# A change to a kernel

A Trainium2 kernel in raw Bass for eight cores. Each change is traced through the code before it is run; then its result is given, and at the end why.

## The inputs

From the reference program:

~~~python
D_MODEL = 1024
BATCH = 32
SEQ = 2048
DEPTH = 2
HEAD_DIM = 64
A_HEADS = 6
A_KV_HEADS = 2
B_HEADS = 6
B_KV_HEADS = 2
C_HEADS = 4
C_Q_RANK = 256
C_KV_RANK = 128
C_NOPE_DIM = 64
C_ROPE_DIM = 32
C_V_DIM = 64
C_QK_DIM = C_NOPE_DIM + C_ROPE_DIM
D_FF = 2816
GRID_W = 64
Q_BLOCK = 128
WINDOW = 128
NUM_BUCKETS = 32
MAX_DISTANCE = 128
ROPE_THETA = 10000.0
ADA_CHUNKS = 9
EPS = 1e-6
NEG_INF = -1e30
A_Q_W = A_HEADS * HEAD_DIM
A_KV_W = A_KV_HEADS * HEAD_DIM
B_Q_W = B_HEADS * HEAD_DIM
B_KV_W = B_KV_HEADS * HEAD_DIM
IN_SIZES = (A_Q_W, A_KV_W, A_KV_W, B_Q_W, B_KV_W, B_KV_W,
            C_Q_RANK, C_KV_RANK, C_ROPE_DIM, D_MODEL, D_MODEL, D_MODEL)
IN_COLS = (A_Q_W + 2 * A_KV_W + B_Q_W + 2 * B_KV_W
           + C_Q_RANK + C_KV_RANK + C_ROPE_DIM + 3 * D_MODEL)
kernel_name = 'hybrid_gated_mixer_encoder'
def setup_inputs(seed: int = 0) -> dict:
    key = jax.random.key(seed)
    ks = jax.random.split(key, 32)
    L, D = DEPTH, D_MODEL
    def nrm(k, shape, scale):
        return jax.random.normal(k, shape, jnp.float32) * scale
    def gain(k, shape):
        return 1.0 + 0.05 * jax.random.normal(k, shape, jnp.float32)
    return {
        'x': nrm(ks[0], (BATCH, SEQ, D), 1.0),
        'c': nrm(ks[1], (BATCH, D), 1.0),
        'ada_w': nrm(ks[2], (L, D, ADA_CHUNKS * D), 0.5 * D ** -0.5),
        'ada_b': nrm(ks[3], (L, ADA_CHUNKS * D), 0.02),
        'norm_ffn1': gain(ks[4], (L, D)),
        'ffn1_w_gu': nrm(ks[5], (L, D, 2 * D_FF), D ** -0.5),
        'ffn1_w_down': nrm(ks[6], (L, D_FF, D), D_FF ** -0.5),
        'norm_mix': gain(ks[7], (L, D)),
        'w_in': nrm(ks[8], (L, D, IN_COLS), D ** -0.5),
        'a_q_norm': gain(ks[9], (L, HEAD_DIM)),
        'a_k_norm': gain(ks[10], (L, HEAD_DIM)),
        'b_sink': nrm(ks[11], (L, B_HEADS), 1.0),
        'rel_bias': nrm(ks[12], (NUM_BUCKETS, B_HEADS), 0.5),
        'c_q_lat_norm': gain(ks[13], (L, C_Q_RANK)),
        'c_w_q_up': nrm(ks[14], (L, C_Q_RANK, C_HEADS * C_QK_DIM), C_Q_RANK ** -0.5),
        'c_kv_lat_norm': gain(ks[15], (L, C_KV_RANK)),
        'c_w_kv_up': nrm(ks[16], (L, C_KV_RANK, C_HEADS * (C_NOPE_DIM + C_V_DIM)), C_KV_RANK ** -0.5),
        'w_br_a': nrm(ks[17], (L, A_Q_W, D), A_Q_W ** -0.5),
        'w_br_b': nrm(ks[18], (L, B_Q_W, D), B_Q_W ** -0.5),
        'w_br_c': nrm(ks[19], (L, C_HEADS * C_V_DIM, D), (C_HEADS * C_V_DIM) ** -0.5),
        'w_out': nrm(ks[20], (L, D, D), D ** -0.5),
        'norm_ffn2': gain(ks[21], (L, D)),
        'ffn2_w_gu': nrm(ks[22], (L, D, 2 * D_FF), D ** -0.5),
        'ffn2_w_down': nrm(ks[23], (L, D_FF, D), D_FF ** -0.5),
        'final_norm': gain(ks[24], (D,)),
    }
~~~

## The kernel

This version passes the check below. Parts that the changes do not touch are left out, as marked.

~~~python
import collections
import numpy as np
import concourse.bass as bass
import concourse.mybir as mybir
from concourse.bass_utils import run_bass_kernel_spmd
F32 = mybir.dt.float32
BF16 = mybir.dt.bfloat16
AF = mybir.ActivationFunctionType
ALU = mybir.AluOpType
D = 1024
S = 2048
KC = 8
FF = 2816
FC = 22
TT = 512
NT = 4
L = 2
EPS = 1e-6
IN_COLS = 4768
NCORES = 8
class Res:
    __slots__ = ("name", "lw", "rd")
    def __init__(self, name):
        self.name = name
        self.lw = None
        self.rd = {}
class Chan:
    def __init__(self, name):
        self.name = name
        self.n = 0
        self.sem = None
class Prog:
    ENG = ("pe", "act", "dve", "pool", "sp")
    def __init__(self, nc, serialize=False):
        self.nc = nc
        self.ops = []
        self.serialize = serialize
        self.eng = {"pe": nc.tensor, "act": nc.scalar, "dve": nc.vector,
                    "pool": nc.gpsimd, "sp": nc.sync}
        self.chans = []
        self.nact = 0
    def chan(self, name):
        c = Chan(name)
        self.chans.append(c)
        return c
    def op(self, eng, fn, reads=(), writes=(), chan=None):
        idx = len(self.ops)
        if eng == "act":
            self.nact += 1
        deps = set()
        rkey = ("c", id(chan)) if chan is not None else eng
        for r in reads:
            if r.lw is not None:
                deps.add((r.lw, True))
        for w in writes:
            if w.lw is not None:
                pw = self.ops[w.lw]
                if not (chan is not None and pw["chan"] is chan and pw["eng"] == eng):
                    deps.add((w.lw, False))
            for k, i in w.rd.items():
                deps.add((i, False))
        if self.serialize and idx > 0:
            deps.add((idx - 1, True))
        for r in reads:
            r.rd[rkey] = idx
        for w in writes:
            w.lw = idx
            w.rd = {}
        ordn = None
        if chan is not None:
            chan.n += 1
            ordn = chan.n
        self.ops.append(dict(eng=eng, fn=fn, deps=deps, chan=chan, ordn=ordn, sig=False))
        return idx
    def emit(self, final_chans=()):
# ... lines 76 to 89 left out
        sem = {e: nc.alloc_semaphore("s_" + e) for e in ("pe", "act", "dve", "pool")}
        for c in self.chans:
            c.sem = nc.alloc_semaphore("c_" + c.name)
# ... lines 93 to 96 left out
        for i, o in enumerate(ops):
            e = o["eng"]
            E = self.eng[e]
# ... lines 100 to 123 left out
        for c in final_chans:
            nc.sync.wait_ge(c.sem, 16 * c.n)
        self.stats = dict(n_ops=len(ops), n_wait=nwait, cnt=dict(cnt))
        return self.stats
def fm(v):
    v = np.asarray(v, np.float32)
    return np.ascontiguousarray(v.reshape(-1, 128).T)
SM = {}
# ... lines 132 to 140 left out
CF_COLS = 1536
SM_COLS = _o
def pack_smalls(inp):
    sm = np.zeros((128, SM_COLS), np.float32)
    def put(key, arr):
        o, w = SM[key]
        assert arr.shape == (128, w), (key, arr.shape)
        sm[:, o:o + w] = arr
    for l in range(L):
# ... lines 150 to 153 left out
        put(("aqn", l), np.tile(np.asarray(inp["a_q_norm"][l], np.float32), 2).reshape(128, 1))
        put(("akn", l), np.tile(np.asarray(inp["a_k_norm"][l], np.float32), 2).reshape(128, 1))
# ... lines 156 to 162 left out
HD = 64
A_SCALE = HD ** -0.5
C_SCALE = 96 ** -0.5
JOB_W = {"gu": 2048, "dn": 1408, "mg0": 2048, "mg1": 2048, "wo": 2048, "kv1": 2048, "kv2": 2048, "kv3": 1792,
         "q1": 2048, "q2": 2048, "q3": 2048, "q4": 2048, "q5": 768}
JOB_N = {"gu": 2 * FC, "dn": 2 * KC * 2, "mg0": KC, "mg1": KC, "wo": 4, "kv1": 1, "kv2": 1, "kv3": 1,
         "q1": 1, "q2": 1, "q3": 1, "q4": 1, "q5": 1}
NCAST = 4
CAST_AHEAD = 4
class Pool:
    def __init__(self, name, bufs):
        self.free = collections.deque((b, Res("%s%d" % (name, i))) for i, b in enumerate(bufs))
    def alloc(self):
        return self.free.popleft()
    def release(self, item):
        self.free.append(item)
class Ring:
    def __init__(self, prog, name, slots, plan, load):
        self.slots = [(s, Res("%s%d" % (name, i)), prog.chan("%s%d" % (name, i))) for i, s in enumerate(slots)]
        self.plan = plan
        self.log = []
        self.load = load
        self.n = [0, 0]
        self.d = [0, 0]
        self.pair = False
        self.rel = 0
        self.loaded = 0
    def start(self):
        if self.plan:
            for _ in range(min(len(self.slots), len(self.plan))):
                self._next()
    def _next(self):
        if self.loaded < len(self.plan):
            key = self.plan[self.loaded]
            self.load(key, *self.slots[self.loaded % len(self.slots)])
            self.loaded += 1
    def set_pair(self, on):
        if on:
            self.n[1], self.d[1] = self.n[0], self.d[0]
        else:
            assert self.n[0] == self.n[1] and self.d[0] == self.d[1]
        self.pair = on
    def use(self, key, sid=0):
        i = self.n[sid]
        self.n[sid] += 1
        if i == len(self.log):
            self.log.append(key)
        assert self.log[i] == key, (self.log[i], key)
        if self.plan:
            assert self.plan[i] == key and i < self.loaded, (key, i, self.loaded)
        s = self.slots[i % len(self.slots)]
        return s[0], s[1]
    def done(self, sid=0):
        self.d[sid] += 1
        lim = min(self.d) if self.pair else self.d[0]
        while self.rel < lim:
            self.rel += 1
            if self.plan:
                self._next()
class Ctx:
    pass
def build(n_seq=4):
    nc = bass.Bass("TRN2", target_bir_lowering=False)
    D_ = {}
    def din(name, shape):
        D_[name] = nc.dram_tensor(name, shape, F32, kind="ExternalInput").ap()
# ... lines 229 to 235 left out
    WB = {}
    for k, w in JOB_W.items():
        din("w_" + k, [L * JOB_N[k], 128, w])
        WB[k] = nc.dram_tensor("b_" + k, [L * JOB_N[k], 128, w], BF16).ap()
    out_d = nc.dram_tensor("out", [n_seq * NT, 128, KC * TT], F32, kind="ExternalOutput").ap()
    tb_d = nc.dram_tensor("tb_scratch", [6, 512], BF16)
    xs_d = nc.dram_tensor("xs", [2, NT, 128, KC * TT], F32).ap()
    hs_d = nc.dram_tensor("hs", [2, NT, 128, KC * TT], BF16).ap()
    os_d = nc.dram_tensor("os", [2, NT, 128, KC * TT], BF16).ap()
    T = {}
    def sb(name, cols, dt=BF16):
        T[name] = nc.alloc_sbuf_tensor(name + "_sb", [128, cols], dt)
        return T[name]
# ... lines 249 to 267 left out
    MODW = 72 * n_seq
# ... lines 269 to 273 left out
    sb("esink", L * 6, F32)
# ... lines 275 to 283 left out
    banks = [nc.alloc_psum_tensor("bank%d" % i, [128, TT], F32) for i in range(8)]
    plan = None
    for _ in range(2):
        P = Prog(nc)
# ... lines 288 to 290 left out
def program(P, n_seq, D_, WB, T, banks, tb_d, xs_d, hs_d, os_d, out_d, plan):
    MODW = 72 * n_seq
# ... lines 293 to 301 left out
    def issue_cast(key):
        kind, i = key
        ch, cres = cast_ch[cast_state["issued"] % NCAST]
        cast_state["issued"] += 1
        wres[key] = Res("wb")
        P.op("pool", lambda E: E.dma_start(out=WB[kind][i], in_=D_["w_" + kind][i]), reads=[cres, tick], writes=[wres[key], cres], chan=ch)
    def load_job(key, slot, res, ch):
        kind, i = key
        if kind == "ada":
            dst = slot[:, 0:2 * KC * 128].bitcast(F32)
            P.op("sp", lambda E: E.dma_start(out=dst, in_=D_["ada"][i]), writes=[res], chan=ch)
            return
        n = cast_idx[key]
        while cast_state["issued"] < min(n + 1 + CAST_AHEAD, len(cast_order)):
            issue_cast(cast_order[cast_state["issued"]])
        P.op("sp", lambda E: E.dma_start(out=slot[:, 0:JOB_W[kind]], in_=WB[kind][i]), reads=[wres[key]], writes=[res], chan=ch)
# ... lines 318 to 320 left out
    def use(ring, key, sid=0):
        if key[0] != "ada" and key not in cast_seen:
            cast_seen[key] = 1
            new_plan["cast"].append(key)
        if plan and sid == 0 and ring is crng:
            credit[0] += credit[1]
            while credit[0] >= 1.0:
                credit[0] -= 1.0
                if cast_state["issued"] < len(cast_order):
                    issue_cast(cast_order[cast_state["issued"]])
        return ring.use(key, sid)
    PA = Pool("pa", banks[0:5])
    PC = Pool("pc", banks[5:8])
    ct = Pool("ct", [T["ct%d" % i] for i in range(3)])
    at = Pool("at", [T["at%d" % i] for i in range(5)])
    st = Pool("st", [T["st%d" % i] for i in range(6)])
    owner = {}
# ... lines 338 to 341 left out
    def bank(own):
        oth = PC if own is PA else PA
        if solo[0] and (not own.free or len(oth.free) > len(own.free)):
            return oth.alloc()
        return own.alloc()
    def unbank(b):
        owner[id(b[1])].release(b)
    cres = Res("consts")
    mres = Res("mods")
    ebres = Res("EB")
# ... lines 352 to 365 left out
    qCr = [Res("qC%d" % j) for j in range(4)]
    oor = [[Res("oo") for _h in range(2)] for _j in range(KC)]
    xsr = [[[Res("xs%d" % t) for _h in range(2)] for t in range(NT)] for _i in range(2)]
    tabr = [Res("tab%d" % i) for i in range(2)]
# ... lines 370 to 372 left out
    for ci in range(2):
        C = Ctx()
        C.sid = ci
        C.X2 = T["X"][:] if ci == 0 else T["X1"]
        act2 = T["act"][:] if ci == 0 else T["act1"]
        C.X = C.X2.rearrange("p (c t) -> p c t", c=KC)
        C.ACT = act2.rearrange("p (f t) -> p f t", f=FC)
        C.Y2 = act2[:, 0:16 * TT].bitcast(F32)
        C.Y = C.Y2.rearrange("p (c t) -> p c t", c=KC)
        C.xr = [Res("x%d_%d" % (ci, c)) for c in range(KC)]
        C.ar = [Res("act%d_%d" % (ci, f)) for f in range(FC)]
        C.own = PC if ci == 0 else PA
        C.ct = ct if ci == 0 else at
        if ci == 0:
            for f in (17, 19, 21):
# ... lines 388 to 390 left out
        else:
            C.mt = at
        mgv = T["mg"][:].rearrange("p (c t) -> p c t", c=4)
        mgr = [Res("mg%d" % c) for c in range(4)]
# ... lines 395 to 399 left out
        C.oich = P.chan("oin%d" % ci)
        C.O2 = T["Oi"] if ci == 0 else T["Oo"]
        C.O = C.O2[:].rearrange("p (c t) -> p c t", c=KC)
        C.oir = [Res("oi%d_%d" % (ci, c)) for c in range(KC)]
# ... lines 404 to 411 left out
    qC = T["qC"].rearrange("p (c t) -> p c t", c=4)
    Oo = T["Oo"][:].rearrange("p (c t) -> p c t", c=KC)
    smalls, condT, ones, epsb, EB, esink = T["smalls"], T["condT"], T["ones"], T["epsb"], T["EB"], T["esink"]
    RA, BONES = T["cbf"][:, 0:128], T["cbf"][:, 128:256]
    mods = T["mods"]
    tabs = [T["tab%d" % i][:].rearrange("p (a t) -> p a t", a=2) for i in range(2)]
    def smcol(key, c=0, n=1):
        o, _ = SM[key]
        return smalls[:, o + c:o + c + n]
    def pe(fn, ns, reads, writes):
        cost[0] += ns
        tick.lw = P.op("pe", fn, reads=reads, writes=writes)
    NS512 = 216.0
    def init():
        for nm in ("cT", "smalls"):
            P.op("sp", lambda E, nm=nm: E.dma_start(out=T[nm][:], in_=D_[nm]), writes=[cres], chan=constch)
        P.op("dve", lambda E: E.memset(ones[:], 1.0), writes=[cres])
        P.op("dve", lambda E: E.memset(epsb[:], EPS), writes=[cres])
        P.op("act", lambda E: E.activation(out=condT[:], in_=T["cT"][:], func=AF.Silu), reads=[cres], writes=[cres])
    ebst = {}
    kvres = kAr + kBr + [r for h in kCr for r in h] + vABr[0] + vABr[1] + vCr + qAr + qBr + qCr
    def init_a():
        cf = T["Oi"][:, 0:2 * CF_COLS].bitcast(F32)
        cfr = C0.oir
        P.op("sp", lambda E: E.dma_start(out=cf, in_=D_["cf"]), writes=cfr, chan=P.chan("cf"))
        P.op("dve", lambda E: E.tensor_copy(out=RA, in_=cf[:, 0:128]), reads=cfr, writes=[cres])
        P.op("dve", lambda E: E.tensor_copy(out=BONES, in_=cf[:, 256:384]), reads=cfr, writes=[cres])
        jt = at.alloc()
        jrev = jt[0][:, 0:64].bitcast(BF16)
        ebst["jrev"] = (jt, jrev)
        P.op("dve", lambda E: E.tensor_copy(out=jrev, in_=cf[:, 1408:1536]), reads=cfr, writes=[jt[1]])
        for l in range(L):
            P.op("act", lambda E, l=l: E.activation(out=esink[:, l * 6:(l + 1) * 6], in_=smcol(("sink", l), 0, 6), func=AF.Exp),
                 reads=[cres], writes=[cres])
        b = bank(PA)
        pe(lambda E, b=b: E.matmul(b[0][0:6, 0:512], lhsT=smcol(("relb", 0), 0, 6)[0:32, :], rhs=cf[0:32, 384:896], start=True, stop=True),
           0, [cres] + cfr, [b[1]])
        tb = at.alloc()
        P.op("act", lambda E, b=b: E.activation(out=tb[0][0:6, :], in_=b[0][0:6, 0:512], func=AF.Exp), reads=[b[1]], writes=[tb[1]])
        unbank(b)
        tbb = st.alloc()
        P.op("dve", lambda E: E.tensor_tensor(out=tbb[0][0:6, :], in0=tb[0][0:6, :], in1=cf[0:6, 896:1408], op=ALU.mult),
             reads=[tb[1]] + cfr, writes=[tbb[1]])
        at.release(tb)
        ebst["tb"] = Res("tbd")
        P.op("sp", lambda E: E.dma_start(out=tb_d.ap(), in_=tbb[0][0:6, :]), reads=[tbb[1]], writes=[ebst["tb"]], chan=P.chan("ebc"))
        st.release(tbb)
    def init_b():
        ebst["s"] = []
        for h in range(6):
            src = bass.AP(tensor=tb_d, offset=h * 512, ap=[[1, 128], [1, 384]])
            s1 = st.alloc()
            P.op("sp", lambda E, s1=s1, src=src: E.dma_start(out=s1[0][:, 0:384], in_=src), reads=[ebst["tb"]], writes=[s1[1]], chan=P.chan("eb%d" % h))
            ebst["s"].append(s1)
    def init_c():
        jt, jrev = ebst["jrev"]
        for h in range(6):
            s1 = ebst["s"][h]
            b = bank(PA)
            pe(lambda E, b=b, s1=s1: E.matmul(b[0][:, 0:384], lhsT=jrev, rhs=s1[0][:, 0:384], start=True, stop=True),
               0, [s1[1], jt[1]], [b[1]])
            st.release(s1)
            P.op("act", lambda E, b=b, h=h: E.activation(out=EB[:, h * 384:(h + 1) * 384], in_=b[0][:, 0:384], func=AF.Copy),
                 reads=[b[1]], writes=[ebres])
            unbank(b)
        at.release(jt)
    def kv_from_ctx():
        w = C1.xr + C1.ar + kvres
        P.op("dve", lambda E: E.memset(T["kA"][:, 0:2], 0.0), writes=w)
        P.op("pool", lambda E: E.memset(T["vAB"], 1.0), writes=vABr[0] + vABr[1])
        P.op("pool", lambda E: E.memset(T["vC"], 1.0), writes=vCr)
        P.op("dve", lambda E: E.memset(T["kC"], 0.0), writes=[r for h in kCr for r in h])
        P.op("pool", lambda E: E.memset(T["qC"], 0.0), writes=qCr)
    def ctx_from_kv():
        P.op("dve", lambda E: E.memset(T["kA"][:, 0:2], 0.0), writes=C1.xr + C1.ar + C1.oir + kvres + [r for x in oor for r in x])
    def mA(l, m, s, c):
        b = l * MODW + ((3 * m + 1) * 8 + c) * n_seq + s
        return mods[:, b:b + 1]
    def mG(l, m, s, c):
        b = l * MODW + ((3 * m + 2) * 8 + c) * n_seq + s
        return mods[:, b:b + 1]
    def mB(l, m, s, c):
        b = l * MODW + (3 * m * 8 + c) * n_seq + s
        return mods[:, b:b + 1]
    ada_jobs = [(l, m, j) for l in range(L) for m in range(3) for j in range(24)]
    ada_state = dict(n=[0, 0])
    def ada_step(sid=0):
        if ada_state["n"][0] >= len(ada_jobs) and sid == 0 or ada_state["n"][sid] >= len(ada_jobs):
# ... lines 500 to 506 left out
        W = slot[:, 0:2 * KC * 128].bitcast(F32).rearrange("p (k j) -> p k j", k=KC)
        b = bank(PC)
        for k in range(KC):
            pe(lambda E, b=b, W=W, k=k: E.matmul(b[0][:, 0:n_seq], lhsT=W[:, k, :], rhs=condT[:, k * n_seq:(k + 1) * n_seq],
                                                 start=(k == 0), stop=(k == KC - 1)), 0, [res, cres], [b[1]])
        crng.done()
        c0 = l * MODW + (m * 24 + j) * n_seq
        P.op("dve", lambda E: E.tensor_scalar(out=mods[:, c0:c0 + n_seq], in0=b[0][:, 0:n_seq], scalar1=smcol(("adab", l), m * 24 + j), scalar2=None, op0=ALU.add),
             reads=[b[1], cres], writes=[mres])
        unbank(b)
        if j == 23:
# ... lines 518 to 520 left out
            for s in range(n_seq):
                P.op("dve", lambda E, s=s: E.scalar_tensor_tensor(
                    out=mv[:, (3 * m + 1) * 8:(3 * m + 2) * 8, s], in0=mv[:, (3 * m + 1) * 8:(3 * m + 2) * 8, s], scalar=1.0, in1=smcol(gk, 0, KC),
                    op0=ALU.add, op1=ALU.mult), reads=[mres, cres], writes=[mres])
                P.op("dve", lambda E, s=s: E.tensor_scalar(
                    out=mv[:, (3 * m + 2) * 8:(3 * m + 3) * 8, s], in0=mv[:, (3 * m + 2) * 8:(3 * m + 3) * 8, s], scalar1=rw, scalar2=None, op0=ALU.mult),
                    reads=[mres], writes=[mres])
    def load_x(C, src, rd):
        for hf in range(2):
            c0 = hf * 4
            P.op("pool", lambda E, c0=c0: E.dma_start(out=C.X2[:, c0 * TT:(c0 + 4) * TT], in_=src[:, c0 * TT:(c0 + 4) * TT]),
                 reads=rd[hf:hf + 1], writes=C.xr[c0:c0 + 4], chan=C.xlch[hf])
    def store_x(C, par, t):
        for hf in range(2):
            c0 = hf * 4
            P.op("pool", lambda E, c0=c0: E.dma_start(out=xs_d[par, t][:, c0 * TT:(c0 + 4) * TT], in_=C.X2[:, c0 * TT:(c0 + 4) * TT]),
                 reads=C.xr[c0:c0 + 4], writes=[xsr[par][t][hf]], chan=C.xsch[hf])
    def store_h(par, t, h):
        P.op("pool", lambda E: E.dma_start(out=hs_d[par, t], in_=h[2][:]), reads=h[1], writes=[hsr[par][t]], chan=hsch[t % 2])
    def load_h(nm, par, t):
        h = hbuf[nm]
        P.op("sp" if nm == "hB" else "pool", lambda E: E.dma_start(out=h[2][:], in_=hs_d[par, t]), reads=[hsr[par][t]], writes=h[1], chan=hch[nm])
        return h
    def load_o(C, par, t):
        P.op("pool", lambda E: E.dma_start(out=C.O2[:], in_=os_d[par, t]), reads=osr[par][t], writes=C.oir, chan=C.oich)
    def square(C, h, c):
        P.op("act", lambda E: E.activation(out=h[0][:, c, :], in_=C.X[:, c, :], func=AF.Square), reads=[C.xr[c]], writes=[h[1][c]])
    def sum_mm(b, h, c):
        pe(lambda E: E.matmul(b[0][:], lhsT=ones[:], rhs=h[0][:, c, :], start=(c == 0), stop=(c == KC - 1)), NS512, [h[1][c], cres], [b[1]])
    def rstd_of(b, nr, nd, tp):
        r = tp.alloc()
        P.op("act", lambda E: E.activation(out=r[0][0:nr, :], in_=b[0][0:nr, :], func=AF.Ln, bias=epsb[0:nr, :], scale=1.0 / nd),
             reads=[b[1], cres], writes=[r[1]])
        P.op("act", lambda E: E.activation(out=r[0][0:nr, :], in_=r[0][0:nr, :], func=AF.Exp, scale=-0.5), reads=[r[1]], writes=[r[1]])
        return r
    def apply_norm(C, b, l, m, s, h):
# ... lines 557 to 559 left out
        for c in range(KC):
            tf = C.ct.alloc()
            P.op("dve", lambda E, tf=tf, c=c: E.tensor_tensor(out=tf[0][:], in0=C.X[:, c, :], in1=r[0][:], op=ALU.mult),
                 reads=[C.xr[c], r[1]], writes=[tf[1]])
# ... lines 564 to 568 left out
    def norm_from_x(C, l, m, s, h):
        b = bank(C.own)
        for c in range(KC):
            square(C, h, c)
            yield ("b", 600)
        yield ("b", 1000)
        for c in range(KC):
            sum_mm(b, h, c)
        yield from apply_norm(C, b, l, m, s, h)
    def x_update(C, h, dc, b, gl, gm, s):
        P.op("dve", lambda E: E.scalar_tensor_tensor(out=C.X[:, dc, :], in0=b[0][:], scalar=mG(gl, gm, s, dc), in1=C.X[:, dc, :], op0=ALU.mult, op1=ALU.add),
             reads=[b[1], C.xr[dc], mres], writes=[C.xr[dc]])
        square(C, h, dc)
    def ffn(C, l, which, s, h, fill=None):
        m = 0 if which == 0 else 2
        for f in range(FC):
            slot, res = use(crng, ("gu", (l * 2 + which) * FC + f), C.sid)
            W = slot[:].rearrange("p (k g j) -> p k g j", k=KC, g=2)
# ... lines 587 to 610 left out
        for dc in range(KC):
            b = bank(C.own)
            for a in range(2):
                slot, res = use(crng, ("dn", ((l * 2 + which) * KC + dc) * 2 + a), C.sid)
                W = slot[:, 0:1408].rearrange("p (f j) -> p f j", f=11)
# ... lines 616 to 632 left out
    def merge_blocks(C, l, h):
        for dc in range(KC):
# ... lines 635 to 638 left out
            BR = s1[:, 1024:2048].rearrange("p (c j) -> p c j", c=8)
# ... lines 640 to 675 left out
        def __init__(self, C, l, h):
            self.g = merge_blocks(C, l, h)
            self.n = 0
            self.mid = False
        def step(self):
            c0 = cost[0]
            self.mid = next(self.g) != "blk"
            if not self.mid:
                self.n += 1
            return cost[0] - c0
    def whole(F):
        while F is not None and F.mid:
            F.step()
            yield None
    def fill_run(F, ns, lim):
        left = ns
        while F is not None and left > 0 and F.n < min(lim, KC):
            left -= F.step() / 0.72
            yield None
        if left > 200:
            yield ("b", left)
    def filled(gen, F, lim):
        while True:
            try:
                r = next(gen)
            except StopIteration as e:
                return e.value
            if r is not None and r[0] == "raw":
                yield ("b", r[1])
            elif r is not None:
                yield from fill_run(F, r[1], lim)
            else:
                yield None
    def merge_out(C, l, s, h):
        sb_ = bank(C.own)
        yield ("raw", 1500)
        for q in range(4):
            slot, res = use(crng, ("wo", l * 4 + q), C.sid)
            W = slot[:].rearrange("p (c k j) -> p c k j", c=2, k=KC)
# ... lines 715 to 731 left out
    def final_norm(C, b, s, t):
        r = rstd_of(b, 128, D, C.ct)
        unbank(b)
        for c in range(KC):
            P.op("dve", lambda E, c=c: E.scalar_tensor_tensor(out=C.Y[:, c, :], in0=C.X[:, c, :], scalar=smcol(("fin", 0), c), in1=r[0][:], op0=ALU.mult, op1=ALU.mult),
                 reads=[C.xr[c], r[1], cres], writes=[C.ar[2 * c], C.ar[2 * c + 1]])
            yield ("b", 800)
        C.ct.release(r)
        P.op("pool", lambda E: E.dma_start(out=out_d[s * NT + t], in_=C.Y2), reads=C.ar[0:16], chan=C.ych)
    def head(C, s, t, h, fill=None, pre=False, F=None):
        if not pre:
            load_x(C, D_["x"][s * NT + t], [])
        yield from fill_run(F, 12000, 4)
        yield from filled(norm_from_x(C, 0, 0, s, h), F, 4)
        yield from whole(F)
        b = yield from filled(ffn(C, 0, 0, s, h, fill), F, KC)
        yield from filled(apply_norm(C, b, 0, 1, s, h), F, KC)
        store_x(C, s % 2, t)
        store_h(s % 2, t, h)
    def heads(s, fill):
        for t in range(NT):
            yield from head(C0, s, t, hbuf["hC%d" % (t % 2)], fill)
    def chain(C, s, l, t, h, F=None, nxt=None):
        par = s % 2
        if F is None:
            F = Filler(C, l, h)
# ... lines 758 to 760 left out
        G = nxt() if nxt else None
# ... lines 762 to 781 left out
    def begin(s, l, t):
        assert plan is None or osn.get((s, l, t)) == 2
        h = load_h("hC%d" % (t % 2), s % 2, t)
        load_o(C0, s % 2, t)
        return Filler(C0, l, h)
    def chains(s, l, after):
        par = s % 2
        if carry[0] is None:
            F = begin(s, l, 0)
            yield ("b", 8000)
        else:
            F = carry[0]
        for t in range(NT):
            load_x(C0, xs_d[par, t], xsr[par][t])
            nx = (s, l, t + 1) if t + 1 < NT else after and (after[0], after[1], 0)
            F = yield from chain(C0, s, l, t, hbuf["hC%d" % (t % 2)], F, nx and (lambda nx=nx: begin(*nx)))
        carry[0] = F
    def chain_one(C, s, l, t):
        par = s % 2
        h = load_h("hC%d" % C.sid, par, t)
        load_o(C, par, t)
        load_x(C, xs_d[par, t], xsr[par][t])
        yield ("b", 8000)
        yield from chain(C, s, l, t, h)
    tabst = dict(i=0)
    def load_tab(which, tt):
        i = tabst["i"]
        tabst["i"] = 1 - i
        P.op("sp", lambda E: E.dma_start(out=T["tab%d" % i][:], in_=D_[which][tt]), writes=[tabr[i]], chan=tabch[i])
        return tabs[i], tabr[i]
# ... lines 812 to 826 left out
    def proj_mm(b, M, W, res, tt):
        for k in range(KC):
            pe(lambda E, k=k: E.matmul(b[0][0:M, :], lhsT=W[:, k, :], rhs=HB[:, k, :], start=(k == 0), stop=(k == KC - 1)),
               NS512, [res, HBr[k]], [b[1]])
    def qk_item(W, res, tt, dst, dres, gain, tab, done=None):
        b = bank(PA)
        proj_mm(b, 128, W, res, tt)
# ... lines 834 to 848 left out
        yield ("b", 1500)
        rope(q, 128, tab, [(slice(0, 128), dst, dres)])
        st.release(q)
    def rope(q, nr, tab, outs):
        tb, tbr = tab()
        b3 = bank(PA)
        pe(lambda E: E.matmul(b3[0][0:nr, :], lhsT=RA[0:nr, 0:nr], rhs=q[0][0:nr, :], start=True, stop=True), NS512, [q[1], cres], [b3[1]])
        t1, t2 = at.alloc(), at.alloc()
        P.op("dve", lambda E: E.tensor_tensor(out=t1[0][0:nr, :], in0=q[0][0:nr, :], in1=tb[0:nr, 0, :], op=ALU.mult), reads=[q[1], tbr], writes=[t1[1]])
        P.op("dve", lambda E: E.tensor_tensor(out=t2[0][0:nr, :], in0=b3[0][0:nr, :], in1=tb[0:nr, 1, :], op=ALU.mult), reads=[b3[1], tbr], writes=[t2[1]])
        unbank(b3)
        for (sl, dst, dres) in outs:
            P.op("dve", lambda E, sl=sl, dst=dst: E.tensor_tensor(out=dst, in0=t1[0][sl, :], in1=t2[0][sl, :], op=ALU.add),
                 reads=[t1[1], t2[1]], writes=[dres])
        at.release(t1)
        at.release(t2)
    def copy_item(W, res, tt, dst, dres, done=None):
        b = bank(PA)
        proj_mm(b, 128, W, res, tt)
        if done:
            done()
        P.op("act", lambda E: E.activation(out=dst, in_=b[0][:], func=AF.Copy), reads=[b[1]], writes=[dres])
        unbank(b)
        yield None
    evn = [0]
    def vevict(dst, b, wr):
        src = b[0][:, 0:256].rearrange("p (m h j) -> p m h j", m=2, h=2)
        for m in range(2):
            P.op("dve", lambda E, m=m: E.tensor_copy(out=dst[:, m], in_=src[:, m]), reads=[b[1]], writes=[wr[m]])
    def vview(v, i):
        return v[:, :, i, :].rearrange("p m (x j) -> p m x j", j=64)[:, :, 0:3:2, :]
    def v_item(W, res, i):
        b = bank(PA)
        o = (i % 4) * 128
        for k in range(KC):
            pe(lambda E, k=k: E.matmul(b[0][:, 0:256], lhsT=HB[:, k, o:o + 128], rhs=W[:, k, :], start=(k == 0), stop=(k == KC - 1)),
               NS512 / 2, [res, HBr[k]], [b[1]])
        vevict(vview(vAB, i), b, [vABr[0][i], vABr[1][i]])
        unbank(b)
        yield None
    def ckv_item(l, slot, res, tt, tab):
        W = slot[:, 0:1280].rearrange("p (k j) -> p k j", k=KC)
        bl = bank(PA)
        proj_mm(bl, 128, W[:, :, 0:128], res, tt)
        sq = st.alloc()
        P.op("act", lambda E: E.activation(out=sq[0][:], in_=bl[0][:], func=AF.Square), reads=[bl[1]], writes=[sq[1]])
        br = bank(PA)
        proj_mm(br, 32, W[:, :, 128:160], res, tt)
        kr = st.alloc()
        P.op("act", lambda E: E.activation(out=kr[0][0:32, :], in_=br[0][0:32, :], func=AF.Copy), reads=[br[1]], writes=[kr[1]])
        unbank(br)
        yield None
        b2 = bank(PA)
        pe(lambda E: E.matmul(b2[0][:], lhsT=ones[:], rhs=sq[0][:], start=True, stop=True), NS512, [sq[1], cres], [b2[1]])
        st.release(sq)
        r = rstd_of(b2, 128, 128, at)
        unbank(b2)
        kvn = st.alloc()
        P.op("dve", lambda E: E.scalar_tensor_tensor(out=kvn[0][:], in0=bl[0][:], scalar=smcol(("ckvn", l)), in1=r[0][:], op0=ALU.mult, op1=ALU.mult),
             reads=[bl[1], r[1], cres], writes=[kvn[1]])
        at.release(r)
        unbank(bl)
        sl = slice(tt * TT, (tt + 1) * TT)
# ... lines 912 to 914 left out
        for p in range(2):
            b = bank(PA)
            pe(lambda E, b=b, p=p: E.matmul(b[0][:], lhsT=slot[:, 1280 + p * 128:1280 + (p + 1) * 128], rhs=kvn[0][:], start=True, stop=True),
               NS512, [res, kvn[1]], [b[1]])
            P.op("act", lambda E, b=b, p=p: E.activation(out=kC[0:64, 2 * p, sl], in_=b[0][0:64, :], func=AF.Copy), reads=[b[1]], writes=[kCr[2 * p][tt]])
            P.op("dve", lambda E, b=b, p=p: E.tensor_copy(out=kC[0:64, 2 * p + 1, sl], in_=b[0][64:128, :]), reads=[b[1]], writes=[kCr[2 * p + 1][tt]])
            unbank(b)
# ... lines 922 to 930 left out
    def lazy_tab(which, tt):
        c = []
        def get():
            if not c:
                c.append(load_tab(which, tt))
            return c[0]
        return get
    def load_item(par, tt, first):
        load_h("hB", par, tt)
        yield ("b", 14000 if first else 12000)
    def kv(s, l):
        par = s % 2
        s1, r1 = use(prng, ("kv1", l))
        s2, r2 = use(prng, ("kv2", l))
        s3, r3 = use(prng, ("kv3", l))
        W1 = s1[:].rearrange("p (k j) -> p k j", k=KC)
        W2 = s2[:].rearrange("p (k j) -> p k j", k=KC)
        items = []
        for tt in range(NT):
            sl = slice(tt * TT, (tt + 1) * TT)
            ta, tc = lazy_tab("ropeA", tt), lazy_tab("ropeC", tt)
            items.append(load_item(par, tt, tt == 0))
            items.append(ckv_item(l, s3, r3, tt, tc))
            items.append(qk_item(W1[:, :, 0:128], r1, tt, kA[:, sl], kAr[tt], smcol(("akn", l)), ta))
            items.append(copy_item(W1[:, :, 128:256], r1, tt, kB[:, sl], kBr[tt]))
            for i in range(4):
                items.append(v_item(W2, r2, tt * 4 + i))
        yield from rr_run(items, 3)
        for _ in range(3):
            prng.done()
    def onorm(ob, sink, outs):
        c = [at.alloc(), at.alloc()]
        for h in range(2):
            P.op("dve", lambda E, h=h: E.tensor_copy(out=c[h][0][:], in_=ob[h][0][:]), reads=[ob[h][1]], writes=[c[h][1]])
            unbank(ob[h])
        def fin():
            tf = at.alloc()
            for h in range(2):
                d = 64 if h == 0 else 0
                kw = {} if sink is None else dict(bias=sink(h, d), scale=1.0)
                P.op("act", lambda E, h=h, d=d, kw=kw: E.activation(out=tf[0][d:d + 64, :], in_=c[h][0][d:d + 64, :], func=AF.Ln, **kw),
                     reads=[c[h][1], cres], writes=[tf[1]])
            P.op("act", lambda E: E.activation(out=tf[0][:], in_=tf[0][:], func=AF.Exp, scale=-1.0), reads=[tf[1]], writes=[tf[1]])
            for h in range(2):
                d = 64 if h == 0 else 0
                o = 64 - d
                dst, dres = outs[h]
                P.op("dve", lambda E, h=h, d=d, o=o, dst=dst: E.tensor_tensor(out=dst, in0=c[h][0][o:o + 64, :], in1=tf[0][d:d + 64, :], op=ALU.mult),
                     reads=[c[h][1], tf[1]], writes=[dres])
            for x in c:
                at.release(x)
            at.release(tf)
        return fin
    def vsel(v, m, i, h):
        return v[:, m, i, h * 64:h * 64 + 128]
    def dense(groups, scale, pair):
        ng = len(groups)
        seq = [(g, kc) for g in range(ng) for kc in range(16)]
        pend = []
        late = []
        obs = {}
        def emit_S(g, kc):
            out = []
            for h in range(2):
                q, qr, k, kr, v, vr, dst = groups[g][h]
                b = bank(PA)
                pe(lambda E, b=b, k=k, q=q, kc=kc: E.matmul(b[0][:], lhsT=k(kc), rhs=q, start=True, stop=True), NS512 / 2 if pair else NS512,
                   [kr(kc), qr], [b[1]])
                out.append(b)
            ps = []
            for h in range(2):
                p = st.alloc()
                b = out[h]
                P.op("act", lambda E, b=b, p=p: E.activation(out=p[0][:], in_=b[0][:], func=AF.Exp, scale=scale), reads=[b[1]], writes=[p[1]])
                unbank(b)
                ps.append(p)
            return ps
        def emit_PV(g, kc, ps):
            if kc == 0:
                obs[g] = [bank(PA), bank(PA)]
            for h in range(2):
                q, qr, k, kr, v, vr, dst = groups[g][h]
                ob = obs[g][h]
                p = ps[h]
                pe(lambda E, ob=ob, p=p, v=v, kc=kc: E.matmul(ob[0][:], lhsT=v(kc), rhs=p[0][:], start=(kc == 0), stop=(kc == 15)),
                   NS512, [vr(kc), p[1]], [ob[1]])
                st.release(p)
            if kc == 15:
                late.append(onorm(obs.pop(g), None, [groups[g][h][6] for h in range(2)]))
        for (g, kc) in seq:
            pend.append((g, kc, emit_S(g, kc)))
            yield None
            if late:
                late.pop(0)()
            if len(pend) > 1:
                emit_PV(*pend.pop(0))
                yield None
        while pend:
            emit_PV(*pend.pop(0))
            yield None
        while late:
            late.pop(0)()
    def window(l, tt):
        kcs = [kc for kc in range(4 * tt - 1, 4 * tt + 5) if 0 <= kc < 16]
        seq = [(j, kc) for j in range(3) for kc in kcs]
        pend = []
        late = []
        obs = {}
        def emit_S(j, kc):
            qb0 = max(kc - 1, 4 * tt)
            qb1 = min(kc + 1, 4 * tt + 3)
            n = (qb1 - qb0 + 1) * 128
            c0 = (qb0 - 4 * tt) * 128
            e0 = (qb0 - (kc - 1)) * 128
            bs = []
            for h in range(2):
                b = bank(PA)
                pe(lambda E, b=b, h=h: E.matmul(b[0][:, 0:n], lhsT=kB[h * 64:(h + 1) * 64, kc * 128:(kc + 1) * 128], rhs=qB[h * 64:(h + 1) * 64, j, c0:c0 + n],
                                                start=True, stop=True), n / 4.8, [kBr[kc // 4], qBr[j]], [b[1]])
                bs.append(b)
            ps = []
            for h in range(2):
                b = bs[h]
                f = at.alloc()
                p = st.alloc()
                e = (j + 3 * h) * 384 + e0
                P.op("act", lambda E, b=b, f=f: E.activation(out=f[0][:, 0:n], in_=b[0][:, 0:n], func=AF.Exp, scale=A_SCALE), reads=[b[1]], writes=[f[1]])
                P.op("dve", lambda E, f=f, p=p, e=e: E.tensor_tensor(out=p[0][:, 0:n], in0=f[0][:, 0:n], in1=EB[:, e:e + n], op=ALU.mult),
                     reads=[f[1], ebres], writes=[p[1]])
                unbank(b)
                at.release(f)
                ps.append(p)
            return (ps, c0, n)
        def emit_PV(j, kc, info):
            ps, c0, n = info
            first, last = kc == kcs[0], kc == kcs[-1]
            if first:
                obs[j] = [bank(PA), bank(PA)]
            for h in range(2):
                ob = obs[j][h]
                p = ps[h]
                pe(lambda E, ob=ob, p=p, h=h: E.matmul(ob[0][:, c0:c0 + n], lhsT=vsel(vAB, 1, kc, h), rhs=p[0][:, 0:n], start=first, stop=last, skip_group_check=True),
                   n / 2.4, [vABr[1][kc], p[1]], [ob[1]])
                st.release(p)
            if last:
                def sink(h, d):
                    o = l * 6 + j + 3 * h
                    return esink[d:d + 64, o:o + 1]
                late.append(onorm(obs.pop(j), sink, [(Oo[h * 64:(h + 1) * 64, 3 + j, :], oor[3 + j][h]) for h in range(2)]))
        for (j, kc) in seq:
            pend.append((j, kc, emit_S(j, kc)))
            yield None
            if late:
                late.pop(0)()
            if len(pend) > 2:
                emit_PV(*pend.pop(0))
                yield None
        while pend:
            emit_PV(*pend.pop(0))
            yield None
        while late:
            late.pop(0)()
    def cq_item(l, W4, r4, tt, tab, done4):
        bl = []
        sqs = []
        for c in range(2):
            b = bank(PA)
            proj_mm(b, 128, W4[:, c], r4, tt)
            sq = st.alloc()
            P.op("act", lambda E, b=b, sq=sq: E.activation(out=sq[0][:], in_=b[0][:], func=AF.Square), reads=[b[1]], writes=[sq[1]])
            bl.append(b)
            sqs.append(sq)
        done4()
        yield None
        b2 = bank(PA)
        for c in range(2):
            pe(lambda E, c=c: E.matmul(b2[0][:], lhsT=ones[:], rhs=sqs[c][0][:], start=(c == 0), stop=(c == 1)), NS512, [sqs[c][1], cres], [b2[1]])
            st.release(sqs[c])
        r = rstd_of(b2, 128, 256, at)
        unbank(b2)
        qn = []
        for c in range(2):
            q = st.alloc()
            P.op("dve", lambda E, c=c, q=q: E.scalar_tensor_tensor(out=q[0][:], in0=bl[c][0][:], scalar=smcol(("cqn", l), c), in1=r[0][:], op0=ALU.mult, op1=ALU.mult),
                 reads=[bl[c][1], r[1], cres], writes=[q[1]])
            unbank(bl[c])
            qn.append(q)
        at.release(r)
        yield None
        s5, r5 = use(prng, ("q5", l))
        W5 = s5[:, 0:768].rearrange("p (c j) -> p c j", c=2)
        def up(o):
            b = bank(PA)
            for c in range(2):
                pe(lambda E, c=c: E.matmul(b[0][:], lhsT=W5[:, c, o:o + 128], rhs=qn[c][0][:], start=(c == 0), stop=(c == 1)), NS512, [r5, qn[c][1]], [b[1]])
            return b
        b = up(256)
        kr = st.alloc()
        P.op("act", lambda E, b=b: E.activation(out=kr[0][:], in_=b[0][:], func=AF.Copy), reads=[b[1]], writes=[kr[1]])
        unbank(b)
        for p in range(2):
            b = up(p * 128)
            P.op("act", lambda E, b=b, p=p: E.activation(out=qC[0:64, 2 * p, :], in_=b[0][0:64, :], func=AF.Copy), reads=[b[1]], writes=[qCr[2 * p]])
            P.op("dve", lambda E, b=b, p=p: E.tensor_copy(out=qC[0:64, 2 * p + 1, :], in_=b[0][64:128, :]), reads=[b[1]], writes=[qCr[2 * p + 1]])
            unbank(b)
# ... lines 1136 to 1141 left out
    def attn(s, l, tt, tabs2):
# ... lines 1143 to 1146 left out
        def chunk(key, c):
            if key not in lazy:
                sl_, rr_ = use(prng, (key, l))
                lazy[key] = (sl_[:].rearrange("p (c k j) -> p c k j", c=2, k=KC), rr_)
            return lazy[key]
        def q_item(j):
            V, rr_ = chunk("q%d" % (j // 2 + 1), j % 2)
            done = prng.done if j % 2 else None
            if j < 3:
                yield from qk_item(V[:, j % 2], rr_, tt, qA[:, j, :], qAr[j], gain, ta, done)
            else:
                yield from copy_item(V[:, j % 2], rr_, tt, qB[:, j - 3, :], qBr[j - 3], done)
        def c_item():
            V, rr_ = chunk("q4", 0)
            yield from cq_item(l, V, rr_, tt, tc, prng.done)
# ... lines 1162 to 1168 left out
        def mk(j, h):
            return (qA[h * 64:(h + 1) * 64, j, :], qAr[j], lambda kc: kA[h * 64:(h + 1) * 64, kc * 128:(kc + 1) * 128], lambda kc: kAr[kc // 4],
                    lambda kc: vsel(vAB, 0, kc, h), lambda kc: vABr[0][kc], (Oo[h * 64:(h + 1) * 64, j, :], oor[j][h]))
        yield from dense([[mk(j, 0), mk(j, 1)] for j in range(3)], A_SCALE, True)
        yield from window(l, tt)
        P.op("sp", lambda E: E.dma_start(out=os_d[par, tt][:, 0:6 * TT], in_=T["Oo"][:, 0:6 * TT]), reads=[r for j in range(6) for r in oor[j]],
             writes=[osr[par][tt][0]], chan=osch)
        osn[(s, l, tt)] = 1
        def mkc(p, h):
            return (qC[:, 2 * p + h, :], qCr[2 * p + h], lambda kc: kC[:, 2 * p + h, kc * 128:(kc + 1) * 128], lambda kc: kCr[2 * p + h][kc // 4],
                    lambda kc: vsel(vC, p, kc, h), lambda kc: vCr[kc], (Oo[h * 64:(h + 1) * 64, 6 + p, :], oor[6 + p][h]))
        yield from dense([[mkc(p, 0), mkc(p, 1)] for p in range(2)], C_SCALE, False)
        P.op("sp", lambda E: E.dma_start(out=os_d[par, tt][:, 6 * TT:8 * TT], in_=T["Oo"][:, 6 * TT:8 * TT]), reads=[r for j in range(6, 8) for r in oor[j]],
             writes=[osr[par][tt][1]], chan=osch2)
        osn[(s, l, tt)] += 1
        return nxt
    osch2 = P.chan("ost2")
    def attns(s, l):
        yield from kv(s, l)
        load_h("hB", s % 2, 0)
        nxt = (lazy_tab("ropeA", 0), lazy_tab("ropeC", 0))
        nxt[0]()
        nxt[1]()
        yield ("b", 6000)
        for tt in range(NT):
            nxt = yield from attn(s, l, tt, nxt)
    def drain(g):
        solo[0] = True
        for _ in g:
            pass
    widx = [0]
    def measure(gens):
        tot = []
        for g in gens:
            c0 = cost[0]
            drain(g)
            tot.append(cost[0] - c0)
        new_plan["weave"].append(tot)
    class Stream:
        def __init__(self, g):
            self.g = g
            self.pe = 0.0
            self.wall = 0.0
            self.alive = True
        def step(self):
            c0, a0 = cost[0], P.nact
            try:
                r = next(self.g)
            except StopIteration:
                self.alive = False
                r = None
            d = cost[0] - c0
            self.pe += d
            self.wall += max(d, 600.0 * (P.nact - a0))
            return r
# ... lines 1224 to 1261 left out
    def half_fill(sid=0):
        fstate[sid] += 1
        if fstate[sid] % 2 == 0:
            ada_step(sid)
# ... lines 1266 to 1270 left out
    for _ in range(24):
# ... lines 1272 to 1285 left out
        two = [x for x in (s, s + 1) if x < n_seq]
        order += [(x, l) for l in range(L) for x in two]
    prev = None
    for n, (s, l) in enumerate(order):
        if prev is None:
            A = heads(1, half_fill) if n_seq > 1 else None
        else:
            A = chains(*prev, (s, l) if n + 1 < len(order) else None)
# ... lines 1294 to 1311 left out
_CACHE = {}
_CONSTS = {}
# ... lines 1314 to 1321 left out
        def angles(pos, dim):
            inv = theta ** (-jnp.arange(0, dim, 2, dtype=jnp.float32) / dim)
            ang = pos.astype(jnp.float32)[:, None] * inv[None, :]
            return np.asarray(jnp.cos(ang)), np.asarray(jnp.sin(ang))
# ... lines 1326 to 1370 left out
    _CONSTS.update(cf=cf, ropeA=ropeA, ropeC=ropeC)
# ... lines 1372 to 1375 left out
    def kp(w):
        return w.reshape(KC, 128, w.shape[-1]).transpose(1, 0, 2)
    def put(key, arrs, w):
        out["w_" + key] = np.ascontiguousarray(np.stack([a.reshape(128, w) for a in arrs]))
# ... lines 1380 to 1404 left out
        def qchunk(base, j):
            return np.concatenate([win[:, :, base + h * 64:base + (h + 1) * 64] for h in (j, j + 3)], axis=2).reshape(128, 1024)
# ... lines 1407 to 1435 left out
def kernel(**inp):
    B = inp["x"].shape[0]
    n_seq = B // NCORES
    if "nc" not in _CACHE:
        _CACHE["nc"] = build(n_seq=n_seq)[0]
    nc = _CACHE["nc"]
    in_maps = make_in_maps(inp, n_seq, NCORES)
    res = run_bass_kernel_spmd(nc, in_maps, core_ids=list(range(NCORES)))
    out = np.stack([r["out"].reshape(n_seq, NT, 128, KC, TT).transpose(0, 1, 4, 3, 2).reshape(n_seq, S, D) for r in res.results])
    return out.reshape(B, S, D).astype(np.float32)
~~~

## The check

Each version is built for the chip and then run in the instruction-level simulator with its race detector on. The run must end, and the outputs must be finite and agree with the reference within bounds. A version can fail by a data race, a semaphore race, a deadlock, NaN or inf, wrong values, a read of memory that it has not written, or a refusal by the build. The simulator fills memory that was never written with NaN and refuses most reads of bytes that still belong to an earlier tile.

## Change 1, to the kernel above

~~~diff
--- before.py
+++ after.py
@@ -443,6 +443,8 @@
         for l in range(L):
             P.op("act", lambda E, l=l: E.activation(out=esink[:, l * 6:(l + 1) * 6], in_=smcol(("sink", l), 0, 6), func=AF.Exp),
                  reads=[cres], writes=[cres])
+            P.op("dve", lambda E, l=l: E.memset(esink[0:64, l * 6:l * 6 + 3], 0.0), reads=[cres], writes=[cres])
+            P.op("dve", lambda E, l=l: E.memset(esink[64:128, l * 6 + 3:l * 6 + 6], 0.0), reads=[cres], writes=[cres])
         b = bank(PA)
         pe(lambda E, b=b: E.matmul(b[0][0:6, 0:512], lhsT=smcol(("relb", 0), 0, 6)[0:32, :], rhs=cf[0:32, 384:896], start=True, stop=True),
            0, [cres] + cfr, [b[1]])
@@ -961,26 +963,30 @@
     def onorm(ob, sink, outs):
         c = [at.alloc(), at.alloc()]
         for h in range(2):
-            P.op("dve", lambda E, h=h: E.tensor_copy(out=c[h][0][:], in_=ob[h][0][:]), reads=[ob[h][1]], writes=[c[h][1]])
+            if sink is None:
+                P.op("dve", lambda E, h=h: E.tensor_copy(out=c[h][0][:], in_=ob[h][0][:]), reads=[ob[h][1]], writes=[c[h][1]])
+            else:
+                P.op("dve", lambda E, h=h: E.tensor_scalar(out=c[h][0][:], in0=ob[h][0][:], scalar1=sink(h), scalar2=None, op0=ALU.add),
+                     reads=[ob[h][1], cres], writes=[c[h][1]])
             unbank(ob[h])
-        def fin():
-            tf = at.alloc()
-            for h in range(2):
-                d = 64 if h == 0 else 0
-                kw = {} if sink is None else dict(bias=sink(h, d), scale=1.0)
-                P.op("act", lambda E, h=h, d=d, kw=kw: E.activation(out=tf[0][d:d + 64, :], in_=c[h][0][d:d + 64, :], func=AF.Ln, **kw),
-                     reads=[c[h][1], cres], writes=[tf[1]])
-            P.op("act", lambda E: E.activation(out=tf[0][:], in_=tf[0][:], func=AF.Exp, scale=-1.0), reads=[tf[1]], writes=[tf[1]])
-            for h in range(2):
-                d = 64 if h == 0 else 0
-                o = 64 - d
-                dst, dres = outs[h]
-                P.op("dve", lambda E, h=h, d=d, o=o, dst=dst: E.tensor_tensor(out=dst, in0=c[h][0][o:o + 64, :], in1=tf[0][d:d + 64, :], op=ALU.mult),
-                     reads=[c[h][1], tf[1]], writes=[dres])
-            for x in c:
-                at.release(x)
-            at.release(tf)
-        return fin
+        tf = at.alloc()
+        todo = []
+        def recip(h, k):
+            d = 64 if h == 0 else 0
+            P.op("dve", lambda E: E.reciprocal(out=tf[0][d:d + 64, k * 256:(k + 1) * 256], in_=c[h][0][d:d + 64, k * 256:(k + 1) * 256]),
+                 reads=[c[h][1]], writes=[tf[1]])
+        def mul(h):
+            d = 64 if h == 0 else 0
+            o = 64 - d
+            dst, dres = outs[h]
+            P.op("dve", lambda E: E.tensor_tensor(out=dst, in0=c[h][0][o:o + 64, :], in1=tf[0][d:d + 64, :], op=ALU.mult),
+                 reads=[c[h][1], tf[1]], writes=[dres])
+            at.release(c[h])
+            if h == 1:
+                at.release(tf)
+        for h in range(2):
+            todo += [lambda h=h: recip(h, 0), lambda h=h: recip(h, 1), lambda h=h: mul(h)]
+        return todo
     def vsel(v, m, i, h):
         return v[:, m, i, h * 64:h * 64 + 128]
     def dense(groups, scale, pair):
@@ -1016,7 +1022,7 @@
                    NS512, [vr(kc), p[1]], [ob[1]])
                 st.release(p)
             if kc == 15:
-                late.append(onorm(obs.pop(g), None, [groups[g][h][6] for h in range(2)]))
+                late.extend(onorm(obs.pop(g), None, [groups[g][h][6] for h in range(2)]))
         for (g, kc) in seq:
             pend.append((g, kc, emit_S(g, kc)))
             yield None
@@ -1073,15 +1079,16 @@
                    n / 2.4, [vABr[1][kc], p[1]], [ob[1]])
                 st.release(p)
             if last:
-                def sink(h, d):
+                def sink(h):
                     o = l * 6 + j + 3 * h
-                    return esink[d:d + 64, o:o + 1]
-                late.append(onorm(obs.pop(j), sink, [(Oo[h * 64:(h + 1) * 64, 3 + j, :], oor[3 + j][h]) for h in range(2)]))
+                    return esink[:, o:o + 1]
+                late.extend(onorm(obs.pop(j), sink, [(Oo[h * 64:(h + 1) * 64, 3 + j, :], oor[3 + j][h]) for h in range(2)]))
         for (j, kc) in seq:
             pend.append((j, kc, emit_S(j, kc)))
             yield None
-            if late:
-                late.pop(0)()
+            for _ in range(2):
+                if late:
+                    late.pop(0)()
             if len(pend) > 2:
                 emit_PV(*pend.pop(0))
                 yield None
~~~

### Trace

1. The diff, hunk by hunk.
- `init_a`: two DVE memsets per layer, on `esink[0:64, l*6:l*6+3]` and `esink[64:128, l*6+3:l*6+6]`, under `cres`.
- `onorm`: with a sink, the PSUM evacuation becomes `tensor_scalar` add of `sink(h)`. `tf` is allocated from `at` at once. ACT Ln/Exp become DVE `reciprocal` in halves of 256 columns. Six deferred closures replace `fin`, and releases move into `mul`.
- `dense`: `late.extend`, still one pop per trip.
- `window`: `sink(h)` is `esink[:, o:o+1]` on 128 partitions, `late.extend`, two pops per trip.

2. Do the memsets zero the right rows? `vsel` takes columns `h*64:h*64+128` of a block laid out by `vview` (`0:3:2`) as V, ones, V. Head 0 gets output on partitions 0–63 and the denominator on 64–127 (`d = 64`). Head 1 gets the reverse (`d = 0`). The column is `o = l*6 + j + 3*h`.
- h=0 uses columns l*6..l*6+2, zeroed on 0:64, the output rows.
- h=1 uses columns l*6+3..l*6+5, zeroed on 64:128, its output rows.
The add leaves the numerator alone and puts exp(sink) on the denominator, the value the old Ln bias supplied.

3. Who writes `esink` before the first read? The Exp writes `esink[:, l*6:(l+1)*6]` on all 128 partitions. Order: Exp(l=0), memset, memset, Exp(l=1), memset, memset. Each declares `reads=[cres], writes=[cres]`, so `op` records `(r.lw, True)` on the predecessor, across ACT and DVE and within DVE. The new `tensor_scalar` lists `cres` in its reads. The lines of `emit` that turn dependencies into waits are left out. The recorded chain covers every pair.

4. Operands. `tensor_scalar`: `in0` an fp32 PSUM bank [128,512], pointer scalar fp32 in SBUF from partition 0, output an `at` tile. That is one PSUM tensor input, on VectorE, which may read PSUM. `reciprocal` works SBUF to SBUF on 64 partitions starting at 0 or 64, input and output alike; the Trainium skill, ScalarE: Activation LUTs, directs reciprocals to VectorE. The `at` shapes are left out, but `jt[0][:, 0:64].bitcast(BF16)` yielding 128 columns shows a 4-byte type, so the output is not narrow. Denominators are sums of exponentials, plus exp(sink) in `window`, so the divisor is positive.

5. Coverage of `tf`. `recip(0,0)` and `recip(0,1)` write `tf[64:128, 0:512]`, which `mul(0)` reads. `recip(1,*)` write `tf[0:64, 0:512]`, which `mul(1)` reads. `mul` reads `tf[1]`, whose last writer is the second half; that half carries a write-after-write dependency on the first. The Trainium skill, VectorE: DVE Perf Modes, warns that consecutive DVE operations need a semaphore or an intervening operation for read-after-write. The second half has the true dependency, and it stands between the first half and `mul`. The same page names two SBUF inputs in different quadrants as a hang risk: `mul` has that form (`o` against `d`), unchanged in text. Its new neighbours are reciprocals and window multiplies. `mul(0)` is followed by `recip(1,0)`, whose input starts in quadrant 0 as `mul(0)`'s first input did, and whose output starts in quadrant 0 as `dst` did. It also carries a write-after-read dependency on `mul(0)` through `tf[1]`. Whether that becomes a wait is in the omitted lines, so this stays a small open risk.

6. Does `at` run dry? It holds 5 tiles, and `alloc` is `popleft`, which raises on an empty deque at build. `onorm` now takes 3 at once and holds them over six closures.
`dense`: `emit_S` and `emit_PV` use only `st` and banks. `emit_PV(g,15)` runs in trip (g+1,0), after that trip's pop. Pops fall in trips (g+1,1)..(g+1,6); the next `onorm` comes 16 trips later. Peak is 3. The last group is flushed by `while late`.

7. `window` with 6 chunks (tt=1,2: kcs 3..8, 7..12). PV lags two trips. PV(0,last) is index 5 and runs at the end of trip 7: 3 held. Trip 8: `emit_S` takes `f`, releases it, takes it again: peak 4. Pops: trip 8 two recips, trip 9 `mul(0)` and `recip(1,0)`, trip 10 `recip(1,1)` and `mul(1)`. All free by trip 10. PV(1,last) is index 11 at trip 13, popped in trips 14–16. After trip 17 `pend` holds indices 16 and 17; the third `onorm` finds 5 free.

8. `window` with 5 chunks (tt=0: kcs 0..4; tt=3: 11..15), 15 trips, 0..14. Index 4 runs at trip 6, pops in trips 7–9. Index 9 runs at trip 11, pops in trips 12, 13, 14, so the sixth closure goes in the last trip. The tail runs indices 13 and 14 with `late` empty and 5 tiles free, then `while late` flushes six closures. No two `onorm` sets overlap in `at`.

9. Does the woven stream take `at` tiles? The printed `chains` and `heads` run on `C0`, with `C.ct = ct`. `C1` uses `at` (`C.ct`, `C.mt`), but its memory aliases the kv buffers, as `kv_from_ctx` and `ctx_from_kv` show, so it does not run beside attention. The assignment of `C0.mt` is left out. `jt` is held from `init_a` to `init_c`, and `window` needs `EB` from `init_c`. Even with it held, 3+1+1 makes 5.

10. Late binding and reuse. `sink(h)` is now called inside `lambda E, h=h`, at emit time. `sink` is the parameter of that `onorm` call, a closure over `j` of that `emit_PV` call and `l` of that `window` call, none rebound. `c`, `tf`, `d`, `o`, `dst` are locals of single calls. After `at.release(c[0])` in `mul(0)`, a later `f` may take that tile; the ACT Exp writing it depends on `w.rd`, whose DVE entry is `mul(0)`, the last reader. `unbank(ob[h])` still follows the evacuation, so the bank count is as before.

11. Stores and removed waits. The DMA `os_d[par, tt][:, 0:6*TT]` reads `oor[0..5]` and is recorded after `window` returns, that is after `while late`. The second store follows the second `dense` in the same way. Each `mul` writes `dres`, so the stores depend on the right writers. The removed ACT operations took DVE→ACT→DVE waits with them, which covered only `c` and `tf`; steps 5 and 10 cover those through their own resources. `P.nact` falls, which shifts the weave, and ring order is checked per ring against a plan rebuilt in the first pass.

12. Weighing. No fault is certain on the printed lines. The tightest count is tt=0 and tt=3 in `window`, closed by `for _ in range(2)` emptying `late` in trip 14. The riskiest new access is `mul` reading both halves of `tf` on the same engine, closed by `reads=[c[h][1], tf[1]]` after `writes=[tf[1]]`. What remains possible is an omitted use of `at` or a rule on the mixed-quadrant multiply's neighbours. The forecast is a pass.

Verdict before the run: it passes the check (chance of passing: 85 in 100).

### Result

The version failed with a data race.

~~~text
RaceCondition: Serialization hazard (Vector (DVE) instruction with SBUF inputs in different quadrants then Vector (DVE) read through the second SBUF read interface): the earlier instruction is DVE instruction #2353 and engine DVE is only synchronized with DVE instructions through #2350 when the current instruction issues; the earlier instruction's two SBUF tensor inputs start in different quadrants (groups of 32 partitions), the current one has two SBUF tensor inputs or may run in a two-port perf mode (trn2: and reads a quadrant of the earlier one's second input), and the engine does not wait until it is empty before any instruction after the earlier one, the current one included: it can hang.
Earlier instruction:
I-31803 : DVE TensorTensor out=[dt.bfloat16@Oo_sb_set+3072:[[4096, 64], [1, 512]]] in=[dt.float32@at4_sb_set:[[512, 64], [1, 512]], dt.float32@at1_sb_set+32768:[[512, 64], [1, 512]]] op=AluOpType.mult  update:S[s_dve]++1
Current instruction:
I-31806 : DVE TensorTensor out=[dt.float32@ct1_sb_set:[[512, 128], [1, 512]]] in=[dt.float32@X_sb_set+1536:[[4096, 128], [1, 512]], dt.float32@ct2_sb_set:[[512, 128], [1, 512]]] op=AluOpType.mult  update:S[s_dve]++1
~~~

## Trying a fix

The earlier instruction is `mul(0)` of the first `qC` group: its output `Oo_sb_set+3072` is column block 6 on partition 0, `at4` starts at partition 0, and `at1+32768` is 32768/512 = partition 64. The current one reads `X` and `ct2` from partition 0 on 128 partitions, as `apply_norm` does, so it shares the second input's quadrants. DVE is synchronized only through #2350, short of #2353. The old `fin` issued both multiplies back to back, and the second started in another quadrant, which holds it until DVE is empty. `todo += [...]` splits them, so the other stream, or `recip(1, 0)`, follows `mul(0)` without a hold. Step 5 weighed only attention's own neighbours. Aligned inputs remove the hazard for both heads, whatever follows: `recip` can write the output rows' partitions.

~~~diff
--- before.py
+++ after.py
@@ -974,5 +974,5 @@
         def recip(h, k):
             d = 64 if h == 0 else 0
-            P.op("dve", lambda E: E.reciprocal(out=tf[0][d:d + 64, k * 256:(k + 1) * 256], in_=c[h][0][d:d + 64, k * 256:(k + 1) * 256]),
+            P.op("dve", lambda E: E.reciprocal(out=tf[0][64 - d:128 - d, k * 256:(k + 1) * 256], in_=c[h][0][d:d + 64, k * 256:(k + 1) * 256]),
                  reads=[c[h][1]], writes=[tf[1]])
         def mul(h):
@@ -980,5 +980,5 @@
             o = 64 - d
             dst, dres = outs[h]
-            P.op("dve", lambda E: E.tensor_tensor(out=dst, in0=c[h][0][o:o + 64, :], in1=tf[0][d:d + 64, :], op=ALU.mult),
+            P.op("dve", lambda E: E.tensor_tensor(out=dst, in0=c[h][0][o:o + 64, :], in1=tf[0][o:o + 64, :], op=ALU.mult),
                  reads=[c[h][1], tf[1]], writes=[dres])
             at.release(c[h])
~~~

Both inputs and the output of each multiply now start at partition `o`, so neither can be the earlier party of this hazard. `recip` reads one tensor and writes 64 partitions away, as the `tensor_copy` from `b[0][64:128, :]` into `kC[0:64]` already does. The two heads still fill disjoint halves of `tf`; operation order, tile counts and resources stay as they were. The remaining risks are a rule on a shifted reciprocal and a later fault that the stop hid. A pass is likely. Chance of passing: 88 in 100.

The patched version passed the check.

The run confirms that aligned inputs clear the reported hazard and that the shifted reciprocal builds and gives values within bounds; the patched version was not run on a chip. It cures the fault: neither multiply has inputs in different quadrants any more, so what the other stream issues next does not matter. No wait is added, and the split into six closures and the sink add stay. Both edits form one repair, untested apart.

## Why change 1 failed

The Trainium skill, VectorE: DVE Perf Modes, gives the rule: after a Vector instruction with two SBUF inputs in different quadrants, a later one that reads a quadrant of its second input through the second read interface needs a wait, a DRAIN or a held instruction in between or must itself be held. The adjacent second multiply was that held instruction. The page's held condition is a model that no vendor document describes; by the page's rule the chip can hang (not run).

The trace in hindsight. Step 5 named the hazard and then misread the neighbours: "`mul(0)` is followed by `recip(1,0)`" and "Its new neighbours are reciprocals and window multiplies". In `dense`, a single `late.pop(0)()` runs per trip and a `yield None` comes before the next pop, so the other stream can record DVE work in between. The lines that weave the streams are left out, but the current instruction in the message, which reads `X` and `ct2`, is such work. Step 6 counted one pop per trip, and step 9 visited the woven stream, both only for `at` tiles.

Step 5 also noted that `recip(1,0)` starts in quadrant 0 like `mul(0)` without drawing the consequence: matching quadrants mean not held, so among the two only a wait on `mul(0)`, which step 5 left open, could end the exposure. "Unchanged in text" was not followed by asking what had protected the old multiply. Step 11 listed removed waits but not this lost adjacency.

The trip counts in steps 6 to 8 recount correctly. Step 12 called `mul` reading both halves of `tf` the riskiest new access, although the order of that access was sound, and left the multiply's neighbours as a remainder.

To carry over. When a change alters what can follow a Vector instruction whose two SBUF tensor inputs start in different quadrants, list the Vector instructions that can now come after it, those of interleaved streams included, up to the first wait on it, explicit DRAIN or held instruction. On trn2 each of them is exposed if what it reads through the second read interface (its second SBUF tensor input, or its first input in a 2-port mode) shares a quadrant with the earlier instruction's second input.
